# A change to a kernel

A Trainium2 kernel in Tile for eight cores. Each change is traced through the code before it is run; then its result is given, and at the end why.

## The inputs

From the reference program:

~~~python
D_MODEL = 1024
BATCH = 1
SEQ = 1024
DEPTH = 1
CHUNK = 64
Q_BLOCK = 128
EPS = 1e-6
CONV_CH = D_MODEL
CONV_WIDTH = 31
MLA_HEADS = 8
QK_NOPE = 128
QK_ROPE = 64
V_DIM = 128
Q_LORA = D_MODEL // 4
KV_LORA = D_MODEL // 4
ROPE_THETA = 10000.0
PEER_HEADS = 8
PEER_KEYS = 128
PEER_EXPERTS = PEER_KEYS * PEER_KEYS
PEER_QDIM = 256
PEER_TOPK = 16
TOKEN_BLOCK = 128
IN_SIZES = (CONV_CH, CONV_CH, Q_LORA, KV_LORA, QK_ROPE, D_MODEL, D_MODEL)
IN_COLS = sum(IN_SIZES)
IN_SPLITS = [int(i) for i in np.cumsum(IN_SIZES)[:-1]]
kernel_name = "hybrid_conformer_mla_peer_block"
_drawn_inputs = setup_float32
def setup_float32(seed: int = 0) -> dict:
    key = jax.random.key(0)
    ks = jax.random.split(key, 24)
    def nrm(k, shape, scale):
        return jax.random.normal(k, shape, dtype=jnp.float32) * scale
    def gain(k, shape):
        return 1.0 + nrm(k, shape, 0.02)
    L = DEPTH
    return {
        "x": nrm(ks[0], (BATCH, SEQ, D_MODEL), 1.0),
        "norm_mix_g": gain(ks[1], (L, D_MODEL)),
        "w_in": nrm(ks[2], (L, D_MODEL, IN_COLS), D_MODEL ** -0.5),
        "b_gate": nrm(ks[3], (L, 2, D_MODEL), 0.02),
        "conv_dw": nrm(ks[4], (L, CONV_WIDTH, CONV_CH), CONV_WIDTH ** -0.5),
        "conv_dw_b": nrm(ks[5], (L, CONV_CH), 0.02),
        "conv_ln_g": gain(ks[6], (L, CONV_CH)),
        "conv_ln_b": nrm(ks[7], (L, CONV_CH), 0.02),
        "conv_w_pw": nrm(ks[8], (L, CONV_CH, D_MODEL), CONV_CH ** -0.5),
        "q_norm_g": gain(ks[9], (L, Q_LORA)),
        "w_q_up": nrm(ks[10], (L, Q_LORA, MLA_HEADS * (QK_NOPE + QK_ROPE)), Q_LORA ** -0.5),
        "kv_norm_g": gain(ks[11], (L, KV_LORA)),
        "w_kv_up": nrm(ks[12], (L, KV_LORA, MLA_HEADS * (QK_NOPE + V_DIM)), KV_LORA ** -0.5),
        "mla_w_o": nrm(ks[13], (L, MLA_HEADS * V_DIM, D_MODEL), (MLA_HEADS * V_DIM) ** -0.5),
        "w_out": nrm(ks[14], (L, D_MODEL, D_MODEL), D_MODEL ** -0.5),
        "norm_ffn_g": gain(ks[15], (L, D_MODEL)),
        "peer_w_q": nrm(ks[16], (L, D_MODEL, PEER_HEADS * PEER_QDIM), D_MODEL ** -0.5),
        "peer_sub_keys": nrm(ks[17], (L, PEER_HEADS, 2, PEER_KEYS, PEER_QDIM // 2), (PEER_QDIM // 2) ** -0.5),
        "peer_u": nrm(ks[18], (L, PEER_EXPERTS, D_MODEL), D_MODEL ** -0.5),
        "peer_v": nrm(ks[19], (L, PEER_EXPERTS, D_MODEL), D_MODEL ** -0.5),
        "norm_final_g": gain(ks[20], (D_MODEL,)),
    }
def setup_float32(seed=0):
    import zlib
    import numpy as np
    out = dict(_drawn_inputs(seed))
    spreads = {}
    factors = {'norm_mix_g': 6.937,
     'b_gate': 8.0,
     'conv_dw_b': 4.627,
     'conv_ln_g': 7.296,
     'conv_ln_b': 8.0,
     'q_norm_g': 8.0,
     'kv_norm_g': 8.0,
     'norm_ffn_g': 8.0,
     'peer_w_q': 3.954,
     'peer_sub_keys': 3.959,
     'peer_u': 4.358,
     'peer_v': 3.944,
     'norm_final_g': 2.951}
    for name, (base, spread) in spreads.items():
        noise = np.random.default_rng([zlib.crc32(name.encode()), seed]).standard_normal(out[name].shape)
        drawn = base * np.exp(spread * noise) if base else spread * noise
        out[name] = __import__('jax').numpy.asarray(drawn.astype(out[name].dtype))
    for name, factor in factors.items():
        out[name] = (out[name] * factor).astype(out[name].dtype)
    return out
def setup_inputs():
    return {k: jnp.asarray(v).astype(jnp.bfloat16) for k, v in setup_float32(0).items()}
~~~

## The kernel

This version passes the check below.

~~~python
import math
from contextlib import ExitStack
import numpy as np
import concourse.bass as bass
from concourse import mybir
from concourse.kernels.custom_comms.mesh import (
    tile_mesh_allgather_device,
    tile_mesh_alltoall_device,
    tile_mesh_einops_device,
)
F32 = mybir.dt.float32
F16 = mybir.dt.float16
BF = mybir.dt.bfloat16
I32 = mybir.dt.int32
U32 = mybir.dt.uint32
AF = mybir.ActivationFunctionType
OP = mybir.AluOpType
GROUPS = [list(range(8))]
EPS = 1e-6
SEQ = 1024
NCAND = 54
NPE = 18
NDV = 5
CAND = [(0, 1, 0, 16), (1, 1, 16, 8), (2, 2, 24, 5), (4, 4, 34, 3), (8, 8, 46, 1)]
def input_shard_spec():
    m = ("core_a", "core_b", "hbm")
    return {
        "x": (None, m, None),
        "conv_dw": (None, None, m),
        "conv_dw_b": (None, m),
        "w_q_up": (None, None, m),
        "w_kv_up": (None, None, m),
        "peer_u": (None, m, None),
        "peer_v": (None, m, None),
    }
def _tables():
    pos = np.arange(SEQ, dtype=np.float32)
    inv = np.float32(10000.0) ** (-np.arange(0, 64, 2, dtype=np.float32) / np.float32(64))
    ang = pos[:, None] * inv[None, :].astype(np.float32)
    c, s = np.cos(ang).astype(np.float32), np.sin(ang).astype(np.float32)
    loc = np.concatenate([c, c, -s, s], axis=1)
    ct = np.concatenate([c.T] * 4, axis=0)
    st = np.concatenate([s.T] * 4, axis=0)
    ident = np.eye(128, dtype=np.float32)
    sel = np.zeros((128, 240), np.float32)
    for r in range(8):
        for p in range(16):
            sel[r * 16 + p, 112 + p] = 1.0
    return loc, np.ascontiguousarray(ct), np.ascontiguousarray(st), ident, sel
def kernel(tc, ins, outs):
    nc = tc.nc
    out = outs[0]
    loc_np, ct_np, st_np, id_np, sel_np = _tables()
    d_loc = nc.inline_tensor(loc_np, name="t_loc")
    d_ct = nc.inline_tensor(ct_np, name="t_ct")
    d_st = nc.inline_tensor(st_np, name="t_st")
    d_id = nc.inline_tensor(id_np, name="t_id")
    d_sel = nc.inline_tensor(sel_np, name="t_sel")
    pid = nc.partition_id()
    V, A, T, G, S = nc.vector, nc.scalar, nc.tensor, nc.gpsimd, nc.sync
    KB = 1024
    def bc(ap, shape):
        return ap.broadcast_to(shape)
    with ExitStack() as es:
        main = es.enter_context(tc.tile_pool(name="main", bufs=1))
        pers = es.enter_context(tc.tile_pool(name="pers", bufs=1))
        ps = es.enter_context(tc.tile_pool(name="ps", bufs=4, space=bass.MemoryType.PSUM))
        psb = es.enter_context(tc.tile_pool(name="psb", bufs=2, space=bass.MemoryType.PSUM))
        def at(off, shape, dt, name):
            return main.tile(shape, dt, name=name, offset=off)
        def mm1(name="mm"):
            return ps.tile([128, 512], F32, name=name, tag="mm")
        def mm1h(name="mmh", dt=F16):
            return ps.tile([128, 1024], dt, name=name, tag="mm")
        def mm2(name="big"):
            return psb.tile([128, 1024], F32, name=name, tag="big")
        early = es.enter_context(ExitStack())
        ep = early.enter_context(tc.tile_pool(name="ep", bufs=1))
        w_in = ins["w_in"][0]
        x = pers.tile([128, 1024], BF, name="x")
        S.dma_start(out=x[:], in_=ins["x"][0])
        gmix = at(84 * KB, [128, 1024], BF, "gmix")
        S.dma_start(out=gmix[:], in_=ins["norm_mix_g"][0:1, :].broadcast_to([128, 1024]))
        idf = pers.tile([128, 128], F32, name="idf")
        S.dma_start(out=idf[:], in_=d_id[:])
        wqkv = at(0, [128, 8, 576], BF, "wqkv")
        S.dma_start(out=wqkv[:], in_=w_in[:, 2048:2624].rearrange("(k p) c -> p k c", p=128))
        loc = at(13 * KB, [128, 128], F32, "loc")
        S.dma_start(out=loc[:], in_=d_loc[bass.ds(pid * 128, 128), :])
        gq = at(14 * KB, [128, 512], BF, "gq")
        S.dma_start(out=gq[:, 0:256], in_=ins["q_norm_g"][0:1, :].broadcast_to([128, 256]))
        S.dma_start(out=gq[:, 256:512], in_=ins["kv_norm_g"][0:1, :].broadcast_to([128, 256]))
        wab = at(9 * KB, [128, 2, 8, 128], BF, "wab")
        for j in range(2):
            S.dma_start(
                out=wab[:, j],
                in_=w_in[:, bass.ds(pid * 128 + j * 1024, 128)].rearrange("(k p) c -> p k c", p=128),
            )
        npow = pers.tile([128, 2], F32, name="npow")
        V.memset(npow[:], -0.5)
        warm = pers.tile([128, 2], F32, name="warm")
        A.activation(out=warm[:], in_=npow[:], func=AF.Exp)
        onesf = pers.tile([128, 128], F32, name="onesf")
        V.memset(onesf[:], 1.0)
        onesm = pers.tile([128, 128], F16, name="onesm")
        V.memset(onesm[:], 1.0 / 1024)
        onesb = pers.tile([128, 2], BF, name="onesb")
        V.memset(onesb[:], 1.0 / 1024)
        u = ep.tile([128, 30 + SEQ], F16, name="u")
        V.memset(u[:, 0:30], 0.0)
        def rstd_of(pool, ss, n, name, w=1, sl=slice(0, 128), eng=None):
            r = pool.tile([128, w], F32, name=name)
            (G if eng is None else eng).tensor_scalar(out=r[sl], in0=ss, scalar1=1.0 / n, scalar2=EPS, op0=OP.mult, op1=OP.add)
            r2 = pool.tile([128, w], F32, name=name + "p")
            G.tensor_tensor(out=r2[sl], in0=r[sl], in1=npow[sl, 0:w], op=OP.pow)
            return r2
        wz = at(96 * KB, [128, 512], F16, "wz")
        V.memset(wz[:], 0.0)
        wps = mm1("wps")
        for _ in range(11):
            T.matmul(wps[:], wz[:, 0:128], wz[:], start=True, stop=True)
        wide = ep.tile([128, 1024], F32, name="wide")
        ss = ep.tile([128, 1], F32, name="ss")
        A.activation(out=wide[:], in_=x[:], func=AF.Square, accum_out=ss[:])
        xg = at(80 * KB, [128, 1024], F32, "xg")
        V.tensor_tensor(out=xg[:], in0=x[:], in1=gmix[:], op=OP.mult)
        rs = rstd_of(ep, ss[:], 1024, "rs0")
        idh = pers.tile([128, 128], F16, name="idh")
        idb = pers.tile([128, 128], BF, name="idb")
        V.tensor_copy(out=idh[:], in_=idf[:])
        V.tensor_copy(out=idb[:], in_=idf[:])
        n = ep.tile([128, 1024], F32, name="n", tag="wide2")
        for b in range(2):
            V.tensor_scalar(
                out=n[:, b * 512 : b * 512 + 512], in0=xg[:, b * 512 : b * 512 + 512], scalar1=rs[:, 0:1], scalar2=None, op0=OP.mult
            )
        nhi = ep.tile([128, 8, 128], F16, name="nhi")
        nlo = ep.tile([128, 8, 128], F16, name="nlo", tag="nlo")
        for b in range(2):
            np_ = mm1("nps")
            for k in range(4):
                kk = b * 4 + k
                T.transpose(np_[:, k * 128 : (k + 1) * 128], n[:, kk * 128 : (kk + 1) * 128], idf[:])
            hv = nhi[:, b * 4 : b * 4 + 4, :].rearrange("p k t -> p (k t)")
            A.copy(out=hv, in_=np_[:])
            V.tensor_tensor(out=nlo[:, b * 4 : b * 4 + 4, :].rearrange("p k t -> p (k t)"), in0=np_[:], in1=hv, op=OP.subtract)
        ct = at(20 * KB, [128, 1024], F32, "ct")
        st = at(24 * KB, [128, 1024], F32, "st")
        nT = at(96 * KB, [128, 8, 1024], F16, "nT")
        tile_mesh_allgather_device(
            tc, nT[:], nhi[:].rearrange("p k t -> p (k t)"), "R p f -> S p R f", replica_groups=GROUPS, stream="a"
        )
        zqa, zqb = mm1("zqa"), mm1("zqb")
        for zp, c0, c1 in ((zqa, 0, 256), (zqb, 256, 576)):
            for h, nn in enumerate((nhi, nlo)):
                for k in range(8):
                    T.matmul(zp[:, 0 : c1 - c0], nn[:, k, :], wqkv[:, k, c0:c1], start=(k == 0 and h == 0), stop=(k == 7 and h == 1))
        atm = ep.tile([128, 640], F32, name="atm", tag="wide2")
        agq = at(16 * KB, [128, 512], F16, "agq")
        agk = at(17 * KB, [128, 640], F16, "agk")
        aq = at(112 * KB, [128, 8, 4, 128], F16, "aq")
        ak = at(120 * KB, [128, 8, 5, 128], F16, "ak")
        ss2 = ep.tile([128, 2], F32, name="ss2")
        A.activation(out=wide[:, 0:256], in_=zqa[:, 0:256], func=AF.Square, accum_out=ss2[:, 0:1])
        rsq = rstd_of(ep, ss2[:, 0:1], 256, "rsq")
        V.scalar_tensor_tensor(out=atm[:, 0:256], in0=zqa[:, 0:256], scalar=rsq[:, 0:1], in1=gq[:, 0:256], op0=OP.mult, op1=OP.mult)
        A.activation(out=wide[:, 256:512], in_=zqb[:, 0:256], func=AF.Square, accum_out=ss2[:, 1:2])
        rsk = rstd_of(ep, ss2[:, 1:2], 256, "rsk")
        ra = at(15 * KB, [128, 64], F32, "ra")
        rb = at(15 * KB + 512, [128, 64], F32, "rb")
        V.tensor_tensor(out=ra[:], in0=zqb[:, 256:320], in1=loc[:, 0:64], op=OP.mult)
        V.tensor_tensor(out=rb[:, 0:32], in0=zqb[:, 288:320], in1=loc[:, 64:96], op=OP.mult)
        V.tensor_tensor(out=rb[:, 32:64], in0=zqb[:, 256:288], in1=loc[:, 96:128], op=OP.mult)
        V.tensor_tensor(
            out=atm[:, 512:640].rearrange("p (b f) -> p b f", b=2), in0=bc(ra[:].unsqueeze(1), [128, 2, 64]),
            in1=bc(rb[:].unsqueeze(1), [128, 2, 64]), op=OP.add,
        )
        V.scalar_tensor_tensor(out=atm[:, 256:512], in0=zqb[:, 0:256], scalar=rsk[:, 0:1], in1=gq[:, 256:512], op0=OP.mult, op1=OP.mult)
        aps = mm1("aps")
        for k in range(2):
            T.transpose(aps[:, k * 128 : (k + 1) * 128], atm[:, k * 128 : (k + 1) * 128], idf[:])
        A.copy(out=agq[:, 0:256], in_=aps[:, 0:256])
        V.tensor_tensor(out=agq[:, 256:512], in0=aps[:, 0:256], in1=agq[:, 0:256], op=OP.subtract)
        tile_mesh_allgather_device(
            tc, aq[:].rearrange("p r a t -> p r (a t)"), agq[:], "R p f -> S p R f", replica_groups=GROUPS, stream="b"
        )
        aps2 = mm1("aps2")
        for k in (2, 3, 4):
            T.transpose(aps2[:, (k - 2) * 128 : (k - 1) * 128], atm[:, k * 128 : (k + 1) * 128], idf[:])
        A.copy(out=agk[:, 0:256], in_=aps2[:, 0:256])
        V.tensor_tensor(out=agk[:, 256:512], in0=aps2[:, 0:256], in1=agk[:, 0:256], op=OP.subtract)
        A.copy(out=agk[:, 512:640], in_=aps2[:, 256:384])
        V.tensor_tensor(out=agk[64:128, 512:640], in0=aps2[64:128, 256:384], in1=agk[64:128, 512:640], op=OP.subtract)
        tile_mesh_allgather_device(
            tc, ak[:].rearrange("p r a t -> p r (a t)"), agk[:], "R p f -> S p R f", replica_groups=GROUPS, stream="c"
        )
        rows = ep.tile([128, 128], BF, name="rows")
        V.memset(rows[:], 0.0)
        V.tensor_copy(out=rows[0:64, 0:1], in_=agk[0:64, 639:640])
        wq = ep.tile([128, 2, 192], BF, name="wq")
        wkv = ep.tile([128, 2, 256], BF, name="wkv")
        for t_ in (wq[0:1, 0, 0:1], wkv[0:1, 0, 0:1], ct[0:1, 0:1], st[0:1, 0:1]):
            V.tensor_copy(out=t_, in_=agk[64:65, 639:640])
        S.dma_start(out=wq[:], in_=ins["w_q_up"][0].rearrange("(k p) c -> p k c", p=128))
        S.dma_start(out=wkv[:], in_=ins["w_kv_up"][0].rearrange("(k p) c -> p k c", p=128))
        S.dma_start(out=rows[0:31, :], in_=ins["conv_dw"][0])
        S.dma_start(out=rows[31:32, :], in_=ins["conv_dw_b"][:, :])
        S.dma_start(out=rows[32:40, :], in_=ins["conv_ln_g"][0].rearrange("(k c) -> k c", k=8))
        S.dma_start(out=rows[40:48, :], in_=ins["conv_ln_b"][0].rearrange("(k c) -> k c", k=8))
        S.dma_start(out=rows[48:64, :], in_=ins["b_gate"][0].rearrange("a (k c) -> (a k) c", c=128))
        S.dma_start(out=ct[:], in_=d_ct[:])
        S.dma_start(out=st[:], in_=d_st[:])
        wq2 = ep.tile([128, 2, 2, 128], BF, name="wq2")
        V.tensor_copy(out=wq2[:, :, 0, 0:64], in_=wq[:, :, 128:192])
        V.tensor_copy(out=wq2[:, :, 0, 64:128], in_=wq[:, :, 128:192])
        for o in (0, 64):
            V.tensor_scalar(out=wq2[:, :, 1, o : o + 32], in0=wq[:, :, 160:192], scalar1=-1.0, scalar2=None, op0=OP.mult)
            V.tensor_copy(out=wq2[:, :, 1, o + 32 : o + 64], in_=wq[:, :, 128:160])
        ksb = ep.tile([128, 16, 128], BF, name="ksb")
        uraw = [at((64 + 8 * b) * KB, [128, 4, 1024], BF, f"uraw{b}") for b in range(4)]
        wg = at(32 * KB, [128, 8, 2048], BF, "wg")
        gffn = pers.tile([128, 1024], BF, name="gffn")
        gfin = pers.tile([128, 1024], BF, name="gfin")
        for t_ in [ksb[0:1, 0, 0:1], wg[0:1, 0, 0:1], gffn[0:1, 0:1], gfin[0:1, 0:1]] + [t[0:1, 0, 0:1] for t in uraw]:
            V.tensor_copy(out=t_, in_=ak[0:1, 0, 0, 0:1])
        S.dma_start(out=wg[:], in_=w_in[:, 2624:4672].rearrange("(k p) c -> p k c", p=128))
        for b in range(4):
            S.dma_start(out=uraw[b][:], in_=ins["peer_u"][0, b * 512 : (b + 1) * 512, :].rearrange("(i p) d -> p i d", p=128))
        S.dma_start(out=ksb[:], in_=ins["peer_sub_keys"][0].rearrange("h c k d -> k (h c) d"))
        for hf in range(2):
            pa, pb = mm1("pa"), mm1("pb")
            for j, p_ in ((1, pb), (0, pa)):
                for k in range(8):
                    T.matmul(p_[:], wab[:, j, k, :], nT[:, hf * 4 : hf * 4 + 4, k * 128 : (k + 1) * 128], start=(k == 0), stop=(k == 7))
            tb = ep.tile([128, 512], F32, name="tb", tag="wide")
            A.activation(out=tb[:], in_=pb[:], func=AF.Tanh, scale=0.5)
            V.scalar_tensor_tensor(
                out=u[:, 30 + hf * 512 : 30 + (hf + 1) * 512], in0=tb[:], scalar=1.0, in1=pa[:], op0=OP.add, op1=OP.mult
            )
        tp = mm1h("tp", BF)
        T.transpose(tp[:, 0:128], rows[:], idb[:])
        dwT = ep.tile([128, 31], F32, name="dwT")
        V.tensor_scalar(out=dwT[:], in0=tp[:, 0:31], scalar1=0.5, scalar2=None, op0=OP.mult)
        vec = ep.tile([128, 17], F32, name="vec")
        V.tensor_copy(out=vec[:], in_=tp[:, 31:48])
        dwb, lnT = vec[:, 0:1], vec[:, 1:17]
        diag = at(96 * KB, [128, NPE, 128], BF, "diag")
        for j in range(NPE):
            if j % 3 == 2:
                A.activation(out=diag[:, j, :], in_=idb[:], func=AF.Copy, scale=dwT[:, j : j + 1])
            else:
                V.tensor_scalar(out=diag[:, j, :], in0=idb[:], scalar1=dwT[:, j : j + 1], scalar2=None, op0=OP.mult)
        accp = at(101 * KB, [128, 1024], F32, "accp")
        accd = at(105 * KB, [128, 1024], F32, "accd")
        def side_taps():
            nd = NPE + NDV
            for j in range(nd, 31):
                if j == nd:
                    G.tensor_scalar(out=accp[:], in0=u[:, j : j + 1024], scalar1=dwT[:, j : j + 1], scalar2=dwb, op0=OP.mult, op1=OP.add)
                else:
                    pr = at((109 if j % 2 else 130) * KB, [128, 1024], F16, f"pr{j % 2}")
                    A.activation(out=pr[:], in_=u[:, j : j + 1024], func=AF.Copy, scale=dwT[:, j : j + 1])
                    G.tensor_tensor(out=accp[:], in0=accp[:], in1=pr[:], op=OP.add)
                yield
                i = NPE + j - nd
                if i < nd:
                    src = u[:, i : i + 1024]
                    if i == NPE:
                        V.tensor_scalar(out=accd[:], in0=src, scalar1=dwT[:, i : i + 1], scalar2=None, op0=OP.mult)
                    else:
                        V.scalar_tensor_tensor(out=accd[:], in0=src, scalar=dwT[:, i : i + 1], in1=accd[:], op0=OP.mult, op1=OP.add)
                    yield
            G.tensor_tensor(out=accp[:], in0=accp[:], in1=accd[:], op=OP.add)
        def two_pass(dst, lhs_of, src_of):
            first = True
            for k in range(2):
                for lo in range(2):
                    T.matmul(dst, lhs_of(k), src_of(k, lo), start=first, stop=(k == 1 and lo == 1))
                    first = False
        qk = at(132 * KB, [128, 2, 2, 1024], F16, "qk")
        qr = ep.tile([128, 2, 1024], F16, name="qr")
        v = ep.tile([128, 8, 128], F16, name="v")
        qa = ep.tile([128, 1024], F32, name="qa", tag="wide")
        qb = ep.tile([128, 1024], F32, name="qb", tag="wide2")
        for j, (dst, tab) in enumerate(((qa, ct), (qb, st))):
            p_ = mm2("qrp")
            for hf in range(2):
                two_pass(
                    p_[:, hf * 512 : (hf + 1) * 512], lambda k: wq2[:, k, j, :],
                    lambda k, lo: aq[:, hf * 4 : hf * 4 + 4, k + 2 * lo, :],
                )
            V.tensor_tensor(out=dst[:], in0=p_[:], in1=tab[:], op=OP.mult)
        for which, (w, src) in enumerate(((wq, aq), (wkv, ak))):
            p_ = mm2("qkp")
            for hf in range(2):
                two_pass(
                    p_[:, hf * 512 : (hf + 1) * 512], lambda k: w[:, k, 0:128],
                    lambda k, lo: src[:, hf * 4 : hf * 4 + 4, k + 2 * lo, :],
                )
            A.copy(out=qk[:, which, 0, :], in_=p_[:])
            V.tensor_tensor(out=qk[:, which, 1, :], in0=p_[:], in1=qk[:, which, 0, :], op=OP.subtract)
            if which == 0:
                V.tensor_tensor(out=qa[:], in0=qa[:], in1=qb[:], op=OP.add)
                A.copy(out=qr[:, 0, :], in_=qa[:])
                V.tensor_tensor(out=qr[:, 1, :], in0=qa[:], in1=qr[:, 0, :], op=OP.subtract)
        for b in range(2):
            vp = mm1("vp")
            for r in range(4):
                for k in range(2):
                    T.matmul(vp[:, r * 128 : (r + 1) * 128], ak[:, b * 4 + r, k, :], wkv[:, k, 128:256], start=(k == 0), stop=(k == 1))
            A.copy(out=v[:, b * 4 : b * 4 + 4, :].rearrange("p r t -> p (r t)"), in_=vp[:])
        wpw = at(32 * KB, [128, 8, 1024], BF, "wpw")
        wo = at(48 * KB, [128, 8, 1024], BF, "wo")
        wout = at(96 * KB, [128, 8, 1024], BF, "wout")
        wpq = at(64 * KB, [128, 8, 2048], BF, "wpq")
        ys = ep.tile([128, 8, 128], F16, name="ys")
        yr = ep.tile([128, 8, 128], F16, name="yr")
        thg = ep.tile([128, 16, 128], F16, name="thg")
        UT = [at(i * 2 * KB, [128, 8, 128], BF, f"UT{i}") for i in range(16)]
        def f_conv():
            cps = [mm1("cp"), mm1("cp")]
            for j in range(NPE):
                for hf in range(2):
                    T.matmul(cps[hf][:], diag[:, j, :], u[:, hf * 512 + j : hf * 512 + j + 512], start=(j == 0), stop=(j == NPE - 1))
                    if j == NPE - 1:
                        V.tensor_tensor(
                            out=ys[:, hf * 4 : hf * 4 + 4, :].rearrange("p r t -> p (r t)"), in0=cps[hf][:],
                            in1=accp[:, hf * 512 : hf * 512 + 512], op=OP.add,
                        )
                    yield
            tile_mesh_alltoall_device(tc, yr[:], ys[:], replica_groups=GROUPS, stream="b")
        keyT = pers.tile([128, 16, 128], BF, name="keyT")
        def f_keys():
            for b in range(2):
                kp = mm1h("kp", BF)
                for j in range(8):
                    T.transpose(kp[:, j * 128 : (j + 1) * 128], ksb[:, b * 8 + j, :], idb[:])
                A.copy(out=keyT[:, b * 8 : b * 8 + 8, :].rearrange("p a t -> p (a t)"), in_=kp[:])
                yield
        def f_gates():
            for m4 in range(4):
                gp = mm1("gp")
                for j in range(4):
                    m = m4 * 4 + j
                    o = gp[:, j * 128 : (j + 1) * 128]
                    T.matmul(o, rows[:], bc(idb[:, 48 + m : 49 + m], [128, 128]), start=True, stop=False)
                    for k in range(8):
                        T.matmul(o, wg[:, k, m * 128 : (m + 1) * 128], nhi[:, k, :], start=False, stop=(k == 7))
                        if k == 3:
                            yield
                    if j == 3:
                        A.activation(
                            out=thg[:, m4 * 4 : m4 * 4 + 4, :].rearrange("p a t -> p (a t)"), in_=gp[:], func=AF.Tanh, scale=0.5
                        )
                    yield
        def f_ut():
            for i in range(16):
                ur = uraw[i // 4][:, i % 4, :]
                up = mm1h("up", BF)
                for k in range(8):
                    T.transpose(up[:, k * 128 : (k + 1) * 128], ur[:, k * 128 : (k + 1) * 128], idb[:])
                    if k == 3:
                        yield
                (A.copy if i % 4 == 3 else V.tensor_copy)(out=UT[i][:].rearrange("p k e -> p (k e)"), in_=up[:])
                yield
        ysl = ep.tile([128, 8, 128], F16, name="ysl", tag="nlo")
        def f_ln():
            mup = mm1("mup")
            for k in range(8):
                T.matmul(mup[:, 0:128], onesm[:], yr[:, k, :], start=(k == 0), stop=(k == 7))
            yc = ep.tile([128, 8, 128], F32, name="yc", tag="wide")
            V.tensor_tensor(out=yc[:], in0=yr[:], in1=bc(mup[:, 0:128].unsqueeze(1), [128, 8, 128]), op=OP.subtract)
            ysq = ep.tile([128, 8, 128], BF, name="ysq", tag="ys")
            A.activation(out=ysq[:], in_=yc[:], func=AF.Square)
            for t_ in (wo, wout):
                V.tensor_copy(out=t_[0:1, 0, 0:1], in_=yr[0:1, 0, 0:1])
            S.dma_start(out=wo[:], in_=ins["mla_w_o"][0].rearrange("(k p) c -> p k c", p=128))
            S.dma_start(out=wout[:], in_=ins["w_out"][0].rearrange("(k p) c -> p k c", p=128))
            yield
            vap = mm1("vap")
            for k in range(8):
                T.matmul(vap[:, 0:1], ysq[:, k, :], onesb[:, 0:1], start=(k == 0), stop=(k == 7))
            vr = rstd_of(ep, vap[:, 0:1], 1.0, "vr", eng=V)
            dr = ep.tile([128, 128], F32, name="dr")
            V.tensor_scalar(out=dr[:], in0=idf[:], scalar1=vr[:, 0:1], scalar2=None, op0=OP.mult)
            yield
            vbp = mm1("vbp")
            T.matmul(vbp[:, 0:128], onesf[:], dr[:], start=True, stop=True)
            V.tensor_tensor(out=yc[:], in0=yc[:], in1=bc(vbp[:, 0:128].unsqueeze(1), [128, 8, 128]), op=OP.mult)
            for k in range(8):
                V.tensor_scalar(
                    out=yc[:, k, :], in0=yc[:, k, :], scalar1=lnT[:, k : k + 1], scalar2=lnT[:, 8 + k : 9 + k], op0=OP.mult, op1=OP.add
                )
            yt = ep.tile([128, 8, 128], F32, name="yt", tag="wide2")
            A.activation(out=yt[:], in_=yc[:], func=AF.Tanh, scale=0.5)
            V.scalar_tensor_tensor(out=ysl[:], in0=yt[:], scalar=1.0, in1=yc[:], op0=OP.add, op1=OP.mult)
            yield
        def f_all():
            conv, ut, gates, ln, side = f_conv(), f_ut(), f_gates(), f_ln(), side_taps()
            next(side)
            for _ in range(2 * NPE):
                if _ == 2 * NPE - 6:
                    for _z in side:
                        pass
                if _ % 2 == 0:
                    next(side, None)
                next(conv)
                yield
                if _ >= 12:
                    next(gates)
                    yield
            for _ in conv:
                pass
            cnt = 0
            for _ in gates:
                yield
                next(ut)
                yield
            S.dma_start(out=wpw[:], in_=ins["conv_w_pw"][0].rearrange("(k p) c -> p k c", p=128))
            for _ in ut:
                yield
                cnt += 1
                if cnt in (1, 8, 11):
                    next(ln)
            for _ in f_keys():
                yield
        gens = [f_all()]
        def fill(cnt):
            while cnt > 0 and gens:
                try:
                    next(gens[0])
                    cnt -= 1
                except StopIteration:
                    gens.pop(0)
        osend = ep.tile([128, 8, 128], F16, name="osend")
        scale = 1.0 / math.sqrt(192.0)
        stt = {}
        def scores(i):
            L = (i + 1) * 128
            sp = mm2("sp")
            qs = slice(i * 128, (i + 1) * 128)
            for c0 in range(0, L, 512):
                c1 = min(L, c0 + 512)
                nr = (c1 - c0) // 128
                r0 = c0 // 128
                o = sp[:, c0:c1]
                T.matmul(o, qk[:, 0, 0, qs], qk[:, 1, 0, c0:c1], start=True, stop=False)
                T.matmul(o, qk[:, 0, 0, qs], qk[:, 1, 1, c0:c1], start=False, stop=False)
                T.matmul(o, qk[:, 0, 1, qs], qk[:, 1, 0, c0:c1], start=False, stop=False)
                T.matmul(o, qr[:, 0, qs], ak[:, r0 : r0 + nr, 4, :], start=False, stop=False)
                T.matmul(o, qr[:, 1, qs], ak[:, r0 : r0 + nr, 4, :], start=False, stop=True)
            V.memset(sp[0:64, L - 64 : L], -1e30)
            mx = ep.tile([128, 1], F32, name="mx", bufs=2)
            V.reduce_max(out=mx[:], in_=sp[:, 0:L], axis=mybir.AxisListType.X)
            nm = ep.tile([128, 1], F32, name="nm", bufs=2)
            V.tensor_scalar(out=nm[:], in0=mx[:], scalar1=-scale, scalar2=None, op0=OP.mult)
            pe = ep.tile([128, 1024], F16, name="pe", bufs=2)
            sm = ep.tile([128, 1], F32, name="sm", bufs=2)
            A.activation(out=pe[:, 0:L], in_=sp[:, 0:L], func=AF.Exp, bias=nm[:, 0:1], scale=scale, accum_out=sm[:])
            rc = ep.tile([128, 1], F32, name="rc", bufs=2)
            V.reciprocal(out=rc[:], in_=sm[:])
            V.tensor_scalar(out=pe[:, 0:L], in0=pe[:, 0:L], scalar1=rc[:, 0:1], scalar2=None, op0=OP.mult)
            stt[i] = pe
        def transposes(i):
            L = (i + 1) * 128
            pe = stt[i]
            tpp = mm1h("tpp")
            for b in range(i + 1):
                T.transpose(tpp[:, b * 128 : (b + 1) * 128], pe[:, b * 128 : (b + 1) * 128], idh[:])
            pT = ep.tile([128, 1024], F16, name="pT", bufs=2)
            V.tensor_copy(out=pT[:, 0:L], in_=tpp[:, 0:L])
            stt[i] = pT
        def pv(i):
            pT = stt[i]
            ot = mm1("ot")
            for b in range(i + 1):
                T.matmul(ot[:, 0:128], v[:, b, :], pT[:, b * 128 : (b + 1) * 128], start=(b == 0), stop=(b == i))
            A.copy(out=osend[:, i, :], in_=ot[:, 0:128])
        fill(8)
        scores(7)
        fill(8)
        for i in range(7, -1, -1):
            if i > 0:
                scores(i - 1)
            fill(7 if i > 4 else 4)
            transposes(i)
            fill(7 if i > 4 else 4)
            pv(i)
        orv = ep.tile([128, 8, 128], F16, name="orv")
        tile_mesh_alltoall_device(tc, orv[:], osend[:], replica_groups=GROUPS, stream="a")
        V.tensor_copy(out=wpq[0:1, 0, 0:1], in_=orv[0:1, 0, 0:1])
        S.dma_start(out=wpq[:], in_=ins["peer_w_q"][0].rearrange("(k p) c -> p k c", p=128))
        S.dma_start(out=gffn[:], in_=ins["norm_ffn_g"][0:1, :].broadcast_to([128, 1024]))
        mg = ep.tile([128, 8, 128], F16, name="mg", tag="yr")
        t0_ = ep.tile([128, 1024], F32, name="br0", tag="wide")
        t1_ = ep.tile([128, 1024], F32, name="br1", tag="wide2")
        for t_, j, w, src in ((t0_, 0, wpw, ysl), (t1_, 1, wo, orv)):
            for b in range(2):
                p_ = mm1("br")
                for mq in range(4):
                    m = b * 4 + mq
                    for k in range(8):
                        T.matmul(p_[:, mq * 128 : (mq + 1) * 128], w[:, k, m * 128 : (m + 1) * 128], src[:, k, :], start=(k == 0), stop=(k == 7))
                cs = slice(b * 512, b * 512 + 512)
                V.scalar_tensor_tensor(
                    out=t_[:, cs], in0=thg[:, j * 8 + b * 4 : j * 8 + b * 4 + 4, :].rearrange("p a t -> p (a t)"), scalar=1.0,
                    in1=p_[:], op0=OP.add, op1=OP.mult,
                )
                if j == 1:
                    V.scalar_tensor_tensor(
                        out=mg[:, b * 4 : b * 4 + 4, :].rearrange("p a t -> p (a t)"), in0=t0_[:, cs], scalar=0.5, in1=t1_[:, cs],
                        op0=OP.mult, op1=OP.add,
                    )
        fill(5)
        hps = [mm1("hp"), mm1("hp")]
        for kb in range(2):
            for hf in range(2):
                for k in range(kb * 4, kb * 4 + 4):
                    T.matmul(hps[hf][:], mg[:, k, :], wout[:, k, hf * 512 : (hf + 1) * 512], start=(k == 0), stop=(k == 7))
        h = pers.tile([128, 1024], F32, name="h")
        wide2_ = ep.tile([128, 1024], F32, name="wide2_", tag="wide")
        hss2 = pers.tile([128, 2], F32, name="hss2")
        hss = pers.tile([128, 1], F32, name="hss")
        hg = ep.tile([128, 1024], F32, name="hg", tag="wide2")
        for b in range(2):
            cs = slice(b * 512, b * 512 + 512)
            V.scalar_tensor_tensor(out=h[:, cs], in0=hps[b][:], scalar=0.5, in1=x[:, cs], op0=OP.mult, op1=OP.add)
            A.activation(out=wide2_[:, cs], in_=h[:, cs], func=AF.Square, accum_out=hss2[:, b : b + 1])
            (V if b else G).tensor_tensor(out=hg[:, cs], in0=h[:, cs], in1=gffn[:, cs], op=OP.mult)
        G.tensor_tensor(out=hss[:], in0=hss2[:, 0:1], in1=hss2[:, 1:2], op=OP.add)
        rs3 = rstd_of(pers, hss[:], 1024, "rs3")
        xn = ep.tile([128, 1024], F16, name="xn", tag="osend")
        V.tensor_scalar(out=xn[:], in0=hg[:], scalar1=rs3[:, 0:1], scalar2=None, op0=OP.mult)
        fill(1000)
        xp = mm1h("xp")
        xnT = pers.tile([128, 8, 128], F16, name="xnT")
        for k in range(8):
            T.transpose(xp[:, k * 128 : (k + 1) * 128], xn[:, k * 128 : (k + 1) * 128], idh[:])
        V.tensor_copy(out=xnT[:].rearrange("p k t -> p (k t)"), in_=xp[:])
        early.close()
        late = es.enter_context(ExitStack())
        lp = late.enter_context(tc.tile_pool(name="lp", bufs=1))
        xa = at(112 * KB, [128, 8, 1024], F16, "xa")
        tile_mesh_allgather_device(
            tc, xa[:], xnT[:].rearrange("p k t -> p (k t)"), "R p f -> S p R f", replica_groups=GROUPS, stream="a"
        )
        qT = at(128 * KB, [128, 16, 128], F16, "qT")
        for m4 in range(4):
            p_ = mm1("pq")
            for j in range(4):
                m = m4 * 4 + j
                for k in range(8):
                    T.matmul(p_[:, j * 128 : (j + 1) * 128], wpq[:, k, m * 128 : (m + 1) * 128], xnT[:, k, :], start=(k == 0), stop=(k == 7))
            A.copy(out=qT[:, m4 * 4 : m4 * 4 + 4, :].rearrange("p a t -> p (a t)"), in_=p_[:])
        sc = at(132 * KB, [128, 16, 128], F32, "sc")
        for m4 in range(4):
            p_ = mm1("psc")
            for j in range(4):
                m = m4 * 4 + j
                T.matmul(p_[:, j * 128 : (j + 1) * 128], qT[:, m, :], keyT[:, m, :], start=True, stop=True)
            A.copy(out=sc[:, m4 * 4 : m4 * 4 + 4, :].rearrange("p a t -> p (a t)"), in_=p_[:])
        Vt = at(32 * KB, [128, 16, 1024], BF, "Vt")
        V.tensor_copy(out=Vt[0:1, 0, 0:1], in_=xa[0:1, 0, 0:1])
        S.dma_start(out=Vt[:], in_=ins["peer_v"][0].rearrange("(i p) d -> p i d", p=128))
        S.dma_start(out=gfin[:], in_=ins["norm_final_g"][:].rearrange("(o c) -> o c", o=1).broadcast_to([128, 1024]))
        sel = pers.tile([128, 240], F16, name="sel")
        G.dma_start(out=sel[:], in_=d_sel[:])
        iit = lp.tile([128, 128, 16], F16, name="iit")
        G.iota(out=iit[:], pattern=[[1, 128], [0, 16]], base=0, channel_multiplier=0, allow_small_or_imprecise_dtypes=True)
        Hg = [lp.tile([128, 8, 128], F16, name=f"Hg{i}") for i in range(16)]
        def u_tile(i):
            p_ = mm2("hu")
            for hf in range(2):
                for k in range(8):
                    T.matmul(
                        p_[:, hf * 512 : (hf + 1) * 512], UT[i][:, k, :], xa[:, hf * 4 : hf * 4 + 4, k * 128 : (k + 1) * 128],
                        start=(k == 0), stop=(k == 7),
                    )
            A.activation(out=Hg[i][:].rearrange("p r t -> p (r t)"), in_=p_[:], func=AF.Gelu_apprx_tanh)
        u_tile(0)
        tv = lp.tile([128, 16, 16], F32, name="tv")
        ti = lp.tile([128, 16, 16], U32, name="ti")
        for j in range(16):
            V.max(out=tv[:, j, 0:8], in_=sc[:, j, :])
            V.max_index(out=ti[:, j, 0:8], in_max=tv[:, j, 0:8], in_values=sc[:, j, :])
            s2 = lp.tile([128, 128], F32, name="s2", bufs=2)
            V.match_replace(out=s2[:], in_to_replace=tv[:, j, 0:8], in_values=sc[:, j, :], imm_value=-3.0e38)
            V.max(out=tv[:, j, 8:16], in_=s2[:])
            V.max_index(out=ti[:, j, 8:16], in_max=tv[:, j, 8:16], in_values=s2[:])
        tf = lp.tile([128, 16, 16], F32, name="tf")
        V.tensor_copy(out=tf[:], in_=ti[:])
        tvr = tv[:].rearrange("p (h c) k -> p h c k", c=2)
        tfr = tf[:].rearrange("p (h c) k -> p h c k", c=2)
        t1 = lp.tile([128, 8, 16], F32, name="t1")
        V.tensor_scalar(out=t1[:], in0=tfr[:, :, 0, :], scalar1=128.0, scalar2=None, op0=OP.mult)
        cand = at(88 * KB + 0, [128, 8, NCAND], F32, "cand")
        code = at(88 * KB + 1792, [128, 8, NCAND], F32, "code")
        for (r0, nr, c0, w) in CAND:
            sh = [128, 8, nr, w]
            def view(t):
                return t[:, :, c0 : c0 + nr * w].rearrange("p h (a b) -> p h a b", a=nr)
            V.tensor_tensor(
                out=view(cand), in0=bc(tvr[:, :, 0, r0 : r0 + nr].unsqueeze(3), sh), in1=bc(tvr[:, :, 1, 0:w].unsqueeze(2), sh), op=OP.add
            )
            V.tensor_tensor(
                out=view(code), in0=bc(t1[:, :, r0 : r0 + nr].unsqueeze(3), sh), in1=bc(tfr[:, :, 1, 0:w].unsqueeze(2), sh), op=OP.add
            )
        qn = lp.tile([128, NCAND], F32, name="qn")
        G.iota(out=qn[:], pattern=[[-1, NCAND]], base=NCAND, channel_multiplier=0, allow_small_or_imprecise_dtypes=True)
        qn8 = bc(qn[:].unsqueeze(1), [128, 8, NCAND])
        V.scalar_tensor_tensor(out=code[:], in0=qn8, scalar=16384.0, in1=code[:], op0=OP.mult, op1=OP.add)
        th = lp.tile([128, 8, 16], F32, name="th")
        def top16(dst, src, nm):
            for hh in range(8):
                V.max(out=dst[:, hh, 0:8], in_=src[:, hh, :])
                c2 = lp.tile([128, NCAND], F32, name="c2", bufs=2)
                V.match_replace(out=c2[:], in_to_replace=dst[:, hh, 0:8], in_values=src[:, hh, :], imm_value=-3.0e38)
                V.max(out=dst[:, hh, 8:16], in_=c2[:])
        top16(th, cand, "a")
        csh = [128, 8, NCAND]
        msk = at(88 * KB + 3584, [128, 8, NCAND], F32, "msk")
        V.tensor_tensor(out=msk[:], in0=cand[:], in1=bc(th[:, :, 15:16], csh), op=OP.is_ge)
        ex = at(88 * KB + 5376, [128, 8, NCAND], F32, "ex")
        V.tensor_tensor(out=ex[:], in0=cand[:], in1=bc(th[:, :, 0:1], csh), op=OP.subtract)
        for i in range(1, 5):
            u_tile(i)
        A.activation(out=ex[:], in_=ex[:], func=AF.Exp)
        V.tensor_tensor(out=code[:], in0=code[:], in1=msk[:], op=OP.mult)
        V.tensor_tensor(out=ex[:], in0=ex[:], in1=qn8, op=OP.add)
        V.tensor_tensor(out=ex[:], in0=ex[:], in1=msk[:], op=OP.mult)
        c16 = lp.tile([128, 8, 16], F32, name="c16")
        e16 = lp.tile([128, 8, 16], F32, name="e16")
        top16(c16, code, "b")
        top16(e16, ex, "c")
        ci = lp.tile([128, 8, 16], I32, name="ci")
        V.tensor_copy(out=ci[:], in_=c16[:])
        cj = lp.tile([128, 3, 8, 16], I32, name="cj")
        V.tensor_scalar(out=cj[:, 0], in0=ci[:], scalar1=7, scalar2=127, op0=OP.logical_shift_right, op1=OP.bitwise_and)
        V.tensor_scalar(out=cj[:, 1], in0=ci[:], scalar1=127, scalar2=None, op0=OP.bitwise_and)
        V.tensor_scalar(out=cj[:, 2], in0=ci[:], scalar1=14, scalar2=None, op0=OP.logical_shift_right)
        cf = lp.tile([128, 3, 8, 16], F32, name="cf")
        V.tensor_copy(out=cf[:], in_=cj[:])
        V.tensor_tensor(out=e16[:], in0=e16[:], in1=cf[:, 2], op=OP.subtract)
        zs = lp.tile([128, 8], F32, name="zs")
        V.reduce_sum(out=zs[:], in_=e16[:], axis=mybir.AxisListType.X)
        V.reciprocal(out=zs[:], in_=zs[:])
        V.tensor_tensor(out=cf[:, 2], in0=e16[:], in1=bc(zs[:].unsqueeze(2), [128, 8, 16]), op=OP.mult)
        for i in range(5, 8):
            u_tile(i)
        cp_ = mm1("cpT")
        for j in range(3):
            T.transpose(cp_[:, j * 128 : (j + 1) * 128], cf[:, j].rearrange("p h k -> p (h k)"), idf[:])
        cT = lp.tile([128, 3, 128], F16, name="cT")
        V.tensor_copy(out=cT[:].rearrange("p a t -> p (a t)"), in_=cp_[:, 0:384])
        Gr = [at((64 + 8 * c) * KB, [128, 8, 512], F16, f"Gr{c}") for c in range(4)]
        o2t = at(128 * KB, [128, 128, 16], F16, "o2t")
        o1t = at(132 * KB, [128, 128, 16], F16, "o1t")
        ogt = at(136 * KB, [128, 128, 16], F16, "ogt")
        Gs = [at((96 + 8 * b) * KB, [128, 128, 32], F16, f"Gs{b}") for b in range(2)]
        def g_chunk(g):
            c, s = g // 2, g % 2
            ts = slice(g * 16, g * 16 + 16)
            sh = [128, 128, 16]
            V.tensor_tensor(out=o1t[:], in0=iit[:], in1=bc(cT[:, 0, ts].unsqueeze(1), sh), op=OP.is_equal)
            V.tensor_tensor(out=ogt[:], in0=o1t[:], in1=bc(cT[:, 2, ts].unsqueeze(1), sh), op=OP.mult)
            V.tensor_tensor(out=o2t[:], in0=iit[:], in1=bc(cT[:, 1, ts].unsqueeze(1), sh), op=OP.is_equal)
            for t4 in range(4):
                gp = mm1("gg")
                for tt in range(4):
                    t = t4 * 4 + tt
                    T.matmul(gp[:, tt * 128 : (tt + 1) * 128], o2t[:, :, t], ogt[:, :, t], start=True, stop=True)
                o = s * 16 + t4 * 4
                A.copy(
                    out=Gs[c % 2][:, :, o : o + 4].rearrange("p i t -> p t i"),
                    in_=gp[:].rearrange("p (t i) -> p t i", t=4),
                )
            if s == 1:
                tile_mesh_alltoall_device(
                    tc, Gr[c][:], Gs[c % 2][:].rearrange("p (s i) t -> p s (i t)", s=8), replica_groups=GROUPS, stream="b"
                )
        for i in range(8, 16):
            g_chunk(i - 8)
            u_tile(i)
        Ac = [at(8 * b * KB, [128, 16, 2, 128], F16, f"Ac{b}") for b in range(2)]
        oa = at(96 * KB, [128, 8, 1024], BF, "oa")
        ob = at(28 * KB, [128, 1024], BF, "ob")
        fsq = at(24 * KB, [128, 1024], F32, "fsq")
        pos_ = [at((16 + 2 * b) * KB, [128, 1024], F16, f"po{b}") for b in range(2)]
        rrs = [at((20 + 2 * b) * KB, [128, 1024], F16, f"rr{b}") for b in range(2)]
        out_v = out[0].rearrange("(r p) d -> p r d", p=128)
        fin = {}
        def v_group(m):
            c, mm = m // 2, m % 2
            po = pos_[mm]
            for hf in range(2):
                vp_ = mm1("vo")
                for i in range(16):
                    T.matmul(vp_[:], Ac[c % 2][:, i, mm, :], Vt[:, i, hf * 512 : (hf + 1) * 512], start=(i == 0), stop=(i == 15))
                (V.tensor_copy if hf else A.copy)(out=po[:, hf * 512 : (hf + 1) * 512], in_=vp_[:])
            tile_mesh_einops_device(
                tc, rrs[mm][:], po[:], rearrange="R (S p) f -> S (R p) f", sizes={"S": 8}, replica_groups=GROUPS, stream="a"
            )
        def f_group(m):
            c, mm = m // 2, m % 2
            if mm == 0:
                fin[c] = mm2("fin")
            for hf in range(2):
                T.matmul(
                    fin[c][:, hf * 512 : (hf + 1) * 512], sel[:, 112 - 16 * m : 240 - 16 * m], rrs[mm][:, hf * 512 : (hf + 1) * 512],
                    start=(mm == 0), stop=(mm == 1),
                )
        def finish(c):
            sl = slice(32 * c, 32 * c + 32)
            V.tensor_tensor(out=h[sl], in0=fin[c][sl], in1=h[sl], op=OP.add)
            fss = lp.tile([128, 1], F32, name=f"fss{c}")
            A.activation(out=fsq[sl], in_=h[sl], func=AF.Square, accum_out=fss[sl])
            rs4 = rstd_of(lp, fss[sl], 1024, f"rs4{c}", 1, sl)
            V.scalar_tensor_tensor(out=ob[sl], in0=h[sl], scalar=rs4[sl, 0:1], in1=gfin[sl], op0=OP.mult, op1=OP.mult)
            tile_mesh_allgather_device(tc, oa[sl], ob[sl], "R p f -> S p R f", replica_groups=GROUPS, stream="b")
            S.dma_start(out=out_v[sl], in_=oa[sl])
        for c in range(4):
            for i in range(16):
                V.tensor_tensor(
                    out=Ac[c % 2][:, i].rearrange("p m (r t) -> p r m t", r=8),
                    in0=Hg[i][:, :, c * 32 : c * 32 + 32].rearrange("p r (m t) -> p r m t", m=2),
                    in1=Gr[c][:, :, i * 32 : i * 32 + 32].rearrange("p r (m t) -> p r m t", m=2),
                    op=OP.mult,
                )
            for mm in range(2):
                m = c * 2 + mm
                v_group(m)
                if m > 0:
                    f_group(m - 1)
                    if mm == 0:
                        finish(c - 1)
        f_group(7)
        finish(3)
~~~

## The check

Each version is built for the chip and then run in the instruction-level simulator with its race detector on. The run must end, and the outputs must be finite and agree with the reference within bounds. A version can fail by a data race, a semaphore race, a deadlock, NaN or inf, wrong values, a read of memory that it has not written, or a refusal by the build. The simulator fills memory that was never written with NaN and refuses most reads of bytes that still belong to an earlier tile. Tile gives a tile its slot at its first write; tiles of one tag take their slots in the order in which the code first writes them, while other ready work may be reordered; a deadlock over slots is found when the kernel is built.

## Change 1, to the kernel above

~~~diff
--- before.py
+++ after.py
@@ -112,7 +112,7 @@
             r = pool.tile([128, w], F32, name=name)
             (G if eng is None else eng).tensor_scalar(out=r[sl], in0=ss, scalar1=1.0 / n, scalar2=EPS, op0=OP.mult, op1=OP.add)
             r2 = pool.tile([128, w], F32, name=name + "p")
-            G.tensor_tensor(out=r2[sl], in0=r[sl], in1=npow[sl, 0:w], op=OP.pow)
+            (G if eng is None else eng).tensor_tensor(out=r2[sl], in0=r[sl], in1=npow[sl, 0:w], op=OP.pow)
             return r2
         wz = at(96 * KB, [128, 512], F16, "wz")
         V.memset(wz[:], 0.0)
@@ -124,11 +124,11 @@
         A.activation(out=wide[:], in_=x[:], func=AF.Square, accum_out=ss[:])
         xg = at(80 * KB, [128, 1024], F32, "xg")
         V.tensor_tensor(out=xg[:], in0=x[:], in1=gmix[:], op=OP.mult)
-        rs = rstd_of(ep, ss[:], 1024, "rs0")
+        rs = rstd_of(ep, ss[:], 1024, "rs0", eng=V)
         idh = pers.tile([128, 128], F16, name="idh")
         idb = pers.tile([128, 128], BF, name="idb")
-        V.tensor_copy(out=idh[:], in_=idf[:])
-        V.tensor_copy(out=idb[:], in_=idf[:])
+        A.copy(out=idh[:], in_=idf[:])
+        A.copy(out=idb[:], in_=idf[:])
         n = ep.tile([128, 1024], F32, name="n", tag="wide2")
         for b in range(2):
             V.tensor_scalar(
@@ -221,12 +221,11 @@
         wg = at(32 * KB, [128, 8, 2048], BF, "wg")
         gffn = pers.tile([128, 1024], BF, name="gffn")
         gfin = pers.tile([128, 1024], BF, name="gfin")
-        for t_ in [ksb[0:1, 0, 0:1], wg[0:1, 0, 0:1], gffn[0:1, 0:1], gfin[0:1, 0:1]] + [t[0:1, 0, 0:1] for t in uraw]:
+        for t_ in [wg[0:1, 0, 0:1], gffn[0:1, 0:1], gfin[0:1, 0:1]] + [t[0:1, 0, 0:1] for t in uraw]:
             V.tensor_copy(out=t_, in_=ak[0:1, 0, 0, 0:1])
         S.dma_start(out=wg[:], in_=w_in[:, 2624:4672].rearrange("(k p) c -> p k c", p=128))
         for b in range(4):
             S.dma_start(out=uraw[b][:], in_=ins["peer_u"][0, b * 512 : (b + 1) * 512, :].rearrange("(i p) d -> p i d", p=128))
-        S.dma_start(out=ksb[:], in_=ins["peer_sub_keys"][0].rearrange("h c k d -> k (h c) d"))
         for hf in range(2):
             pa, pb = mm1("pa"), mm1("pb")
             for j, p_ in ((1, pb), (0, pa)):
@@ -372,10 +371,11 @@
             V.tensor_tensor(out=yc[:], in0=yr[:], in1=bc(mup[:, 0:128].unsqueeze(1), [128, 8, 128]), op=OP.subtract)
             ysq = ep.tile([128, 8, 128], BF, name="ysq", tag="ys")
             A.activation(out=ysq[:], in_=yc[:], func=AF.Square)
-            for t_ in (wo, wout):
+            for t_ in (wo, wout, ksb):
                 V.tensor_copy(out=t_[0:1, 0, 0:1], in_=yr[0:1, 0, 0:1])
             S.dma_start(out=wo[:], in_=ins["mla_w_o"][0].rearrange("(k p) c -> p k c", p=128))
             S.dma_start(out=wout[:], in_=ins["w_out"][0].rearrange("(k p) c -> p k c", p=128))
+            S.dma_start(out=ksb[:], in_=ins["peer_sub_keys"][0].rearrange("h c k d -> k (h c) d"))
             yield
             vap = mm1("vap")
             for k in range(8):
@@ -407,20 +407,20 @@
                 next(conv)
                 yield
                 if _ >= 12:
-                    next(gates)
+                    next(gates, None)
+                    yield
+                    next(gates, None)
                     yield
             for _ in conv:
                 pass
+            for _ in gates:
+                pass
+            S.dma_start(out=wpw[:], in_=ins["conv_w_pw"][0].rearrange("(k p) c -> p k c", p=128))
             cnt = 0
-            for _ in gates:
-                yield
-                next(ut)
-                yield
-            S.dma_start(out=wpw[:], in_=ins["conv_w_pw"][0].rearrange("(k p) c -> p k c", p=128))
             for _ in ut:
                 yield
                 cnt += 1
-                if cnt in (1, 8, 11):
+                if cnt in (10, 16, 20):
                     next(ln)
             for _ in f_keys():
                 yield
~~~

### Trace

1. The hunks, in order.
- `rstd_of`: the `pow` moves from G to `eng` when one is passed. It touches `r`, `r2` and `npow`, all SBUF.
- `rs0` gets `eng=V`. The copies into `idh` and `idb` move from V to A.
- `ksb` leaves the dummy-write list that reads `ak`, and its load is removed from there.
- In `f_ln`, `ksb` joins the dummy writes that read `yr`, and its load follows `wout`'s.
- In `f_all`, gates are advanced twice per trip from trip 12, the interleaved gates/ut loop becomes a drain, and `wpw`'s load comes before all ut work. `ln` is stepped at cnt 10, 16 and 20 instead of 1, 8 and 11. This touches `ysl`, `yc`, `yt`, `wo`, `wout`, tags `wide`, `wide2` and `nlo`, and PSUM tag `mm`.

2. `pow` on V. Calls with `eng=V` are `rs0` and `vr`. Operands of the `pow` are `r[sl]` and `npow[sl, 0:1]`, both F32 SBUF at partition 0, so the two inputs start in one quadrant. The PSUM input `vap` enters only the `tensor_scalar`, already on V. The Trainium skill does not list which ALU operations V accepts, so legality of `pow` there stays unproven by the printed lines, and it carries a small residual risk.

3. The A copies of `idh` and `idb` read `idf` and write F16 and BF in SBUF with shapes [128, 128]. A may read and write SBUF. Values 0 and 1 are exact. Readers (`diag`, the `rows` transpose, the `pe` transposes) come later in the code, so Tile orders them. Nothing wrong there.

4. `ksb`. Writers are now the dummy copy from `yr[0:1, 0, 0:1]` (F16 to BF, one partition) and the DMA, both in the first segment of `f_ln`. The reader is `f_keys`, entered only after `for _ in ut` ends. The ut generator yields 16 × 2 = 32 times and the first segment of `ln` runs at cnt 10, so the write precedes the read in code. The removed block took only `ksb`'s wait on `ak`; the new wait is on `yr`. Closed by `if cnt in (10, 16, 20)`.

5. Gates count. `f_gates` yields 4 × 4 × 2 = 32 times. Trips 12 to 35 are 24 trips with two calls each, 48 calls. Calls 1 to 32 fall in trips 12 to 27; call 33 in trip 28 finishes the generator, and later ones return None. No StopIteration escapes. PSUM: `f_conv` holds two `mm` tiles, `f_gates` one, attention the fourth, as before. `wpw` at 32 KB spans 16 KB, over the first half of `wg` (32 to 64 KB); all `wg` reads are now in code before its load.

6. Is `f_all` still advanced far enough at each consumer? The yields: the conv loop gives 36, plus 2 × 24 = 48, in total 84. The gates drain gives none. Then ut gives 32, so yields 85 to 116. The cnt increment stands after `yield`, so `cnt == 10` is reached on resuming after yield 94, that is, during call 95. `cnt == 16` comes during call 101 and `cnt == 20` during call 105.

7. Calls made by `fill`. Before the attention loop: 8 + 8 = 16. For i = 7, 6, 5: 7 + 7 each, 42. For i = 4 down to 0: 4 + 4 each, 40. The sum is 98 before `orv`. Then `fill(5)` brings it to 103, after the branch loop, and `fill(1000)` runs the rest after `xn`.

8. Old count for comparison: 36 + 24 = 60, then 8 remaining gates × 2 = 16, so 76. cnt 1, 8 and 11 were reached in calls 78, 85 and 88, all at or below 98. Three segments of `ln` were therefore emitted before the branch loop.

9. New version at call 98: only segment one of `ln` has run (call 95). It writes `yc`, `ysq`, `wo`, `wout` and `ksb`. Segment two (`vap`, `vr`, `dr`) waits for call 101, inside `fill(5)`. Segment three, with `V.scalar_tensor_tensor(out=ysl[:], in0=yt[:], ...)`, waits for call 105, inside `fill(1000)`.

10. Who reads `ysl` before that? The branch loop: `for t_, j, w, src in ((t0_, 0, wpw, ysl), (t1_, 1, wo, orv))` with `T.matmul(..., src[:, k, :], ...)`. It stands between call 98 and `fill(5)`. So its first pass, 64 matmuls over two banks, reads `ysl` with no earlier write anywhere in the code. Does another line write it under that name? The only one is in segment three. `ysl` has tag `nlo`, whose slot was last held by `nlo`, and a tile gets its slot only at its first write. No write precedes the read, so it can neither have data nor an ordering on a producer; the later write is merely a write after a read. The fault is certain on every schedule that keeps code-order dependencies.

11. Tag order has a second consequence. `wide` order is now `yc`, `t0_`, `wide2_`; `t0_` needs `yc` released, and `yc`'s last reader is the `ysl` line, which also needs `yt`. `wide2` order is `t1_`, `hg`, `yt`; `yt` needs `t1_` released, whose reader `mg` needs `t0_`. So `t0_` → `yc` release → `yt` → `t1_` release → `mg` → `t0_` is a cycle. This would be a build-time slot deadlock were the premature read let through.

12. The rest, briefly. `wpq` at 64 to 96 KB lies over `uraw`; at call 98 ut has done 14 items, so i = 7 to 15 still read `uraw` after `wpq`'s first write in code. The old version already had i = 15 there (ut item 30 at call 98), so a new tile can wait for later readers; more such waiting is not itself a fault. `UT` and `keyT` are consumed after `fill(1000)`, which drains everything. `wo` is loaded in call 95, ahead of its reader.

13. Weighing. The reading matmuls of `ysl` depend only on `wpw`, a free `mm` slot and `ysl` itself, which has no producer ahead of them, so they are met before the scheduler could run out of ready work on the `t0_` cycle. The premature read ranks first, the slot deadlock second, and V's `pow` a distant third. The forecast is that the version fails by reading a tile not yet written.

Verdict before the run: it reads memory that it has not written, or goes out of bounds (chance of passing: 3 in 100).

### Result

The version deadlocked.

~~~text
concourse.bass_interp.DeadlockException: Deadlock detected!
Tile br0_1090 (needed by I-1125, InstTensorScalarPtr from kernel.py::505) is waiting for a slot of tag 'wide' of pool 'ep' (bufs=1); all of that tag's slots are held by yc_1046.
Tile wpq_472 (needed by I-1086, InstTensorCopy from kernel.py::491) is waiting for a slot of tag 'offset=65536 bytes=32768 bufs=1 align_bytes=32' of pool 'main' (bufs=1); live tiles on the bytes of that tag's free slots: uraw2_313, uraw3_314.
If the tiles on a line above must be live at the same time, raise bufs= for their tag or give some of them another tag.
If tiles on the same bytes must be live at the same time, give one of them other bytes, for example with offset= or a larger ring window.
Core 0, ins I-1087, InstDMACopy from kernel.py::492 deadlocked waiting for instruction I-1086, InstTensorCopy from kernel.py::491 to complete in instruction I-1087
Core 0, ins I-1194, InstTensorScalarPtr from kernel.py::510 deadlocked waiting for instruction I-1125, InstTensorScalarPtr from kernel.py::505 to complete in instruction I-1194
Core 0, ins I-1229, InstTensorScalarPtr from kernel.py::510 deadlocked waiting for instruction I-1159, InstTensorScalarPtr from kernel.py::505 to complete in instruction I-1229
Core 0, ins I-1272, InstMatmult from kernel.py::519 deadlocked waiting for instruction I-1194, InstTensorScalarPtr from kernel.py::510 to complete in instruction I-1272
Core 0, ins I-1273, InstMatmult from kernel.py::519 deadlocked waiting for instruction I-1194, InstTensorScalarPtr from kernel.py::510 to complete in instruction I-1273
Core 0, ins I-1273, InstMatmult from kernel.py::519 deadlocked waiting for instruction I-1272, InstMatmult from kernel.py::519 to start in instruction I-1273
Core 0, ins I-1274, InstMatmult from kernel.py::519 deadlocked waiting for instruction I-1273, InstMatmult from kernel.py::519 to start in instruction I-1274
Core 0, ins I-1275, InstMatmult from kernels/tile_own_2a35d231e
~~~

## Trying a fix

Step 11 found it: br0_1090 is t0_, waiting for tag 'wide' held by yc_1046, whose last reader follows the branch loop. Steps 6 to 9 place `if cnt in (10, 16, 20):` at fault; the third ln segment must be emitted by call 98. wpq_472's wait on uraw2_313 and uraw3_314 is likely a consequence.

~~~diff
--- before.py
+++ after.py
@@ -421,5 +421,5 @@
                 yield
                 cnt += 1
-                if cnt in (10, 16, 20):
+                if cnt in (6, 9, 12):
                     next(ln)
             for _ in f_keys():
~~~

A count c is reached in call 85 + c, so the segments run in calls 91, 94 and 97, inside the 98. `ysl` is then written before the branch loop, and the orders become yc, br0 and yt, br1, hg. `wpq` still waits for transposes emitted later, but these need only mm slots that now drain. Residual risks are pow on V, which the deadlock may have hidden, and the later conv tiles holding two mm slots; both look small. Chance of passing: 86 in 100.

The patched version stopped with an error in the simulator.

~~~text
concourse.bass_interp.WorkerFailure: Worker process crashed during simulation: 1 (exit code 1), 2 (exit code 1), 3 (exit code 1), 5 (exit code 1), 6 (exit code 1), 7 (exit code 1), 8 (exit code 1)
Worker 1 raised NotImplementedError: DVE TensorTensor wait:S[DVE_88]>=9 out=[dt.float32@rs0p_165_set:[[1, 128], [1, 1]]] in=[dt.float32@rs0_163_set:[[1, 128], [1, 1]], dt.float32@npow_132_set:[[2, 128], [1, 1]]] op=AluOpType.pow  update:S[DVE_88]++1 layer=timed_kernel: pow has no VectorE implementation on trn2 (neuron-cc rejects it); use GpSimd
(The other workers' errors are in this exception's `raised`, and on stderr.)
~~~

### A second try, on top of the first

The first try's cause held: the slot deadlock is gone, and a second fault that it hid now shows. Worker 1 stops at the DVE TensorTensor with op pow, output rs0p_165 and inputs rs0_163 and npow_132, because pow has no VectorE implementation on trn2. In `rstd_of` the change gave the second instruction `(G if eng is None else eng)`, and `rs = rstd_of(ep, ss[:], 1024, "rs0", eng=V)` passes V. `vr` passes V too and would stop the same way. The repair puts pow on GpSimd for both calls. The helper's pow line serves both, while `eng=V` may stay: `vr` needs it because its `tensor_scalar` reads PSUM, which GpSimd cannot touch, and `rs0` keeps its scale step on V. The pow operands `r`, `npow` and `r2` are all in SBUF.

~~~diff
--- before.py
+++ after.py
@@ -113,5 +113,5 @@
             (G if eng is None else eng).tensor_scalar(out=r[sl], in0=ss, scalar1=1.0 / n, scalar2=EPS, op0=OP.mult, op1=OP.add)
             r2 = pool.tile([128, w], F32, name=name + "p")
-            (G if eng is None else eng).tensor_tensor(out=r2[sl], in0=r[sl], in1=npow[sl, 0:w], op=OP.pow)
+            G.tensor_tensor(out=r2[sl], in0=r[sl], in1=npow[sl, 0:w], op=OP.pow)
             return r2
         wz = at(96 * KB, [128, 512], F16, "wz")
~~~

Every `rstd_of` call now runs its pow on G, as in the passing version, and Tile orders G after the V `tensor_scalar`, as it already did for `vr`. No other printed line puts pow on another engine. No tile or slot is added. What stays untested is the simulation past `rs0`: the doubled gates calls, the later `ksb` load and the early `wpw` load. Their orders were recounted and look sound, so a third hidden fault is unlikely. Chance of passing: 90 in 100.

The patched version passed the check.

The last run confirms the moved `ln` segments and the GpSimd `pow` together; nothing was run on a chip. The patch cures both faults. It gives up the `ln` points 10, 16 and 20 and the V `pow`; the segments still come later than in the first kernel, in calls 91, 94 and 97 against 78, 85 and 88. No run tested the other hunks alone. The 16 `next(gates, None)` calls that find gates finished (calls 33 to 48) are still each followed by a yield. Dropping those yields at `if _ >= 12:` would put counts 10, 16 and 20 in calls 79, 85 and 89, which is another place to mend.

## Why change 1 failed

The check states that tiles of one tag are first written in code order and that a slot deadlock is found at build; a slot frees only after its tile's last access. Before the change, segment three of `f_ln` was emitted in call 88 of 98, so `yt` preceded `br1` and `hg`, and `yc` could be released before `br0`.

In the failing version segment three came in call 105, after `br1` and `hg`. So `br0` waited for `yc`, whose last reader needs `yt`, and `yt` stood behind `hg`, which needs `h`, the `hp` matmuls, `mg` and so `br0`. The late `up` tiles likely stuck behind the two `hp` tiles in tag `mm`, which kept `uraw` live under `wpq`.

The second fault has its own rule, given by the simulator's message: `pow` has no VectorE implementation on trn2, and neuron-cc rejects it. Before the change, `rstd_of` issued `pow` on G whatever `eng` was.

On a chip. The build stops while the instructions are being ordered, so no program exists and nothing reaches a chip.

The trace in hindsight. Step 13 went wrong. It says the matmuls reading `ysl` "are met before the scheduler could run out of ready work", and ranks the premature read first. The check states that a slot deadlock is found when the kernel is built, whereas an unwritten read shows in the simulator, which needs a finished program. That sentence alone would have reversed the ranking. The counts in steps 5 to 9 hold, and the unwritten read of `ysl` in step 10 is real in the code, though no run reached it.

Step 11 had the cycle. Its last sentence, which lets the deadlock occur only if the premature read were let through, is wrong for the same reason as step 13.

Step 12 says of `wpq` that more waiting "is not itself a fault". The patched version bears that out: tiles 7 to 15 still read `uraw` after `wpq` in code, and it passes. "14 items" there means 14 yields, seven tiles.

Step 2 left the legality of `pow` on V open, and step 13 made it "a distant third". It was a certain fault, hidden by the deadlock.

In the patched version the three segments run in calls 91, 94 and 97, before the branch loop, and `pow` is back on G.

To carry over. When a change alters how often a filler generator yields, or the counts at which it steps another generator, recount which call emits each of its tiles against every consumer and the first-write order of shared tags. If the same displacement gives both a slot cycle and an unwritten read, the cycle is met first, because the build finds it. A build failure can hide an operation that the engine lacks, so an operation moved to another engine needs its own check.
